# A change to a kernel

A Trainium2 kernel in Tile. Each change is traced through the code before it is run; then its result is given, and at the end why.

## The inputs

From the reference program:

~~~python
D_MODEL = 1024
BATCH = 1
SEQ = 512
DEPTH = 2
DEC_BATCH = 8
DEC_SEQ = 1
PAST_LEN = 2048
PAGE_SIZE = 128
N_META = 16
N_A_LAYERS = DEPTH // 2
N_B_LAYERS = DEPTH - N_A_LAYERS
SSM_EXPAND = 2
D_INNER = SSM_EXPAND * D_MODEL
SSM_HEAD_DIM = 64
SSM_HEADS = D_INNER // SSM_HEAD_DIM
SSM_GROUPS = 4
SSM_HEADS_PER_GROUP = SSM_HEADS // SSM_GROUPS
SSM_STATE = 128
D_CONV = 4
CONV_DIM = D_INNER + 2 * SSM_GROUPS * SSM_STATE
IN_PROJ_DIM = 2 * D_INNER + 2 * SSM_GROUPS * SSM_STATE + SSM_HEADS
SSD_CHUNK = 128
DIFF_HEADS = 8
DIFF_QK_DIM = 64
DIFF_V_DIM = 2 * DIFF_QK_DIM
ROT_DIM = DIFF_QK_DIM // 4
ROPE_THETA = 500000.0
Q_BLOCK = 128
D_FF = ((8 * D_MODEL + 3 * 256 - 1) // (3 * 256)) * 256
DEEPNORM_ALPHA = (2 * DEPTH) ** 0.25
DEEPNORM_BETA = (8 * DEPTH) ** -0.25
NORM_EPS = 1e-5
kernel_name = "yoco_mamba2_diffattn_decoder_step"
~~~

## The kernel

This version passes the check below. Parts that the changes do not touch are left out, as marked.

~~~python
import heapq
import math
from contextlib import ExitStack
import numpy as np
import concourse.bass as bass
import concourse.tile as tile
from concourse import mybir
F32 = mybir.dt.float32
F32R = mybir.dt.float32r
BF16 = mybir.dt.bfloat16
I32 = mybir.dt.int32
AF = mybir.ActivationFunctionType
# ... lines 13 to 16 left out
P = 128
T = 536
NPR = 528
# ... lines 20 to 37 left out
def bc(ap, axis, n):
    a = [list(x) for x in ap.ap]
    a.insert(axis, [0, n])
    return bass.AP(tensor=ap.tensor, offset=ap.offset, ap=a)
# ... lines 42 to 81 left out
        self.busy = False
class Kernel:
    def __init__(self, tc, ins, outs):
        self.tc, self.nc = tc, tc.nc
        self.i, self.o = ins, outs
        self.S = Sched()
        self.S.tc = tc
    def mmr(self, out, l, r, start, stop):
        self.S.t += max(r.free_size(), 256) / 2400.0
        return self.nc.tensor.matmul(out, lhsT=l, rhs=r, start=start, stop=stop)
    def mmf(self, out, l, r, start=True, stop=True, share=1):
        self.S.t += max(4 * r.free_size() / 2400.0, 0.21) / share
        return self.nc.tensor.matmul(out, lhsT=l, rhs=r, start=start, stop=stop)
    def tr(self, out, in_, n):
        self.S.t += 0.11
        return self.nc.tensor.transpose(out, in_, self.ident[:n, :n])
    def ps(self, tag):
        return self.pp.tile([P, 512], F32, tag=tag, name="ps_" + tag)
    def gps(self):
        t = self.ps("g%d" % (self.gi % self.gn))
        self.gi += 1
        return t
    def wplan(self):
        i = self.i
        q = []
        def add(name, m, k0, k1):
            q.append((name, m, k0, k1))
        add("w_dt", 0, 0, 8)
        for m in XBC + list(range(16)):
            add("w_in", m, 0, 8)
        def groups(*gs):
            for g in gs:
                for name, m, parts in g:
                    for k0, k1 in parts:
                        add(name, m, k0, k1)
        groups(*[[("w_out", m, ((8, 16), (0, 8)))] for m in range(8)])
        for l in range(2):
            if l == 1:
                for h in range(8):
                    for w in ("w_k", "w_v", "w_q"):
                        add(w, h, 0, 8)
                for m in range(8):
                    add("w_o", m, 0, 6)
                for m in (0, 4):
                    add("w_o", m, 6, 8)
            for part in range(2):
                for j in range(11):
                    add("w_gate%d" % l, part * 11 + j, 0, 8)
                    add("w_up%d" % l, part * 11 + j, 0, 8)
                for m in range(8):
                    add("w_down%d" % l, m, part * 11, part * 11 + 6)
                    add("w_down%d" % l, m, part * 11 + 6, part * 11 + 11)
        self.wq = q
        self.wload = 0
        self.wsplit = 0
        self.wnext = 0
        self.wt = {}
    def wensure(self, load, split):
        nc = self.nc
        while self.wload < min(load, len(self.wq)):
            name, m, k0, k1 = self.wq[self.wload]
            n = k1 - k0
            mw = 32 if name == "w_dt" else P
            raw = self.wpool.tile([P, 8, P], F32, tag="raw", name="raw", bufs=3)
            if n == 2:
                n = 8
                src = self.i[name][m:m + 4][:, :, k0:k1, :].rearrange("m p k c -> p m (k c)")
                nc.scalar.dma_start(out=raw.rearrange("p (m k) c -> p m (k c)", k=2), in_=src)
            else:
                nc.scalar.dma_start(out=raw[:, :n, :mw], in_=self.i[name][m][:, k0:k1, :])
            self.wt[self.wload] = (raw, n, mw)
            self.wload += 1
        while self.wsplit < min(split, len(self.wq)):
            raw, n, mw = self.wt[self.wsplit]
            hi = self.wpool.tile([P, 8, P], F32R, tag="whi", name="whi", bufs=4)
            lo = self.wpool.tile([P, 8, P], F32R, tag="wlo", name="wlo", bufs=4)
            r = raw[:, :n, :mw]
            nc.scalar.copy(hi[:, :n, :mw], r)
            eng = self.lo_engine()
            eng.tensor_tensor(out=lo[:, :n, :mw], in0=r, in1=hi[:, :n, :mw].bitcast(F32), op=ALU.subtract)
# ... lines 162 to 168 stand in the diff
        i = self.wnext
        self.wnext += n
        self.wensure(i + n, i + n)
        out = [self.wt.pop(i + j) for j in range(n)]
        return out
    def wahead(self, n):
        self.wensure(self.wnext + max(n, 3), self.wnext + n)
    def unit(self, ps, chunks, xk, cols, m=P):
        c0, n = cols
        k = 0
        tot = sum(c[2] for c in chunks)
        for hi, lo, kc, mw in chunks:
            for j in range(kc):
                xh, xl = xk(k)
                xh, xl = xh[:, c0:c0 + n], xl[:, c0:c0 + n]
                self.mmr(ps[:m, :n], hi[:, j, :mw], xh, k == 0, False)
                self.mmr(ps[:m, :n], hi[:, j, :mw], xl, False, False)
                self.mmr(ps[:m, :n], lo[:, j, :mw], xh, False, k == tot - 1)
                k += 1
                if j % 2 == 1:
                    self.S.pump()
        self.S.pump()
    def split(self, hi, lo, x):
        self.nc.scalar.copy(hi, x)
        self.nc.vector.tensor_tensor(out=lo, in0=x, in1=hi.bitcast(F32), op=ALU.subtract)
    def ln_shift(self, m, tv, c0, n):
        V, A = self.nc.vector, self.nc.scalar
        kv = self.stat[0][:, c0:c0 + n]
        if m == 0:
            pk = self.ps(self.lnps[0])
            self.mmf(pk[:, :n], self.ones, tv)
            A.activation(kv, pk[:, :n], AF.Copy, scale=1.0 / P)
        V.tensor_tensor(out=tv, in0=tv, in1=kv, op=ALU.subtract)
    def ln_sum(self, m, tv, c0, n, fast):
        V, A, G = self.nc.vector, self.nc.scalar, self.nc.gpsimd
        sv, qv = (x[:, c0:c0 + n] for x in self.stat[1:])
        E = V if fast else G
        if m == 0:
            A.activation(qv, tv, AF.Square)
            G.tensor_scalar(out=sv, in0=tv, scalar1=1.0, scalar2=0.0, op0=ALU.mult, op1=ALU.add)
        else:
            sq = self.sp.tile([P, 268], F32, tag="sg", name="ln_sq", bufs=2)
            A.activation(sq[:, :n], tv, AF.Square)
            (V if fast == 2 else G).tensor_tensor(out=sv, in0=sv, in1=tv, op=ALU.add)
            E.tensor_tensor(out=qv, in0=qv, in1=sq[:, :n], op=ALU.add)
    def ln(self, t3, s2, q2, li, n, hilo=None, xf_out=None, after=None):
        nc = self.nc
        V, A, G = nc.vector, nc.scalar, nc.gpsimd
        yield 0.9
        pm, pv = (self.ps("c"), self.ps("d")) if n == 8 else (self.ps(self.lnps[0]), self.ps(self.lnps[1]))
        self.mmf(pm[:, :n], self.ones, s2)
        self.mmf(pv[:, :n], self.ones, q2)
        md = self.sp.tile([P, LNW], F32, tag="ln_md", name="ln_md")[:, :n]
        rs = self.sp.tile([P, LNW], F32, tag="ln_rs", name="ln_rs")[:, :n]
        mdi = A.activation(md, pm[:, :n], AF.Copy, scale=1.0 / 1024)
        A.activation(rs, pm[:, :n], AF.Square, scale=1.0 / 1024)
        V.scalar_tensor_tensor(out=rs, in0=pv[:, :n], scalar=1.0 / 1024, in1=rs, op0=ALU.mult, op1=ALU.subtract)
        V.tensor_scalar(out=rs, in0=rs, scalar1=0.0, scalar2=None, op0=ALU.max)
        self.rsqrt(rs, rs, 1.0, mdi)
        for k in range(8):
            if k % 2 == 0:
                t2 = t3[:, k:k + 2, :]
                (G if k >= 4 and n > 8 and not self.tight(li) else V).tensor_tensor(
                    out=t2, in0=t2, in1=bc(md, 1, 2), op=ALU.subtract)
                V.tensor_tensor(out=t2, in0=t2, in1=bc(rs, 1, 2), op=ALU.mult)
            w, b = self.lnw[:, li, k:k + 1], self.lnb[:, li, k:k + 1]
            if hilo is not None:
                hi, lo = hilo(k)
                A.activation(hi, t3[:, k, :], AF.Identity, bias=b, scale=w)
            if xf_out is not None:
                xf = xf_out(k)
            else:
                xf = self.sp.tile([P, LNW], F32, tag="lx", name="ln_xf", bufs=2)[:, :n]
            if (hilo is None and k % 2 == 0) or (self.tight(li) and k in KACT):
                A.activation(xf, t3[:, k, :], AF.Identity, bias=b, scale=w)
            else:
                E1 = V if self.tight(li) else G
                E1.tensor_scalar(out=xf, in0=t3[:, k, :], scalar1=w, scalar2=b, op0=ALU.mult, op1=ALU.add)
            if hilo is not None:
                (V if k % 2 == 0 or self.tight(li) else G).tensor_tensor(out=lo, in0=xf, in1=hi.bitcast(F32), op=ALU.subtract)
# ... lines 249 to 254 left out
    def rsqrt(self, out, in_, scale, after=None):
        A = self.nc.scalar
        p = out.partition_size()
        l = A.activation(out, in_, AF.Ln, bias=self.eps[:p, :], scale=scale)
        e = A.activation(out, out, AF.Exp, scale=-0.5)
# ... lines 260 to 268 left out
    def build(self):
        nc, tc = self.nc, self.tc
        with ExitStack() as ctx:
            self.cp = ctx.enter_context(tc.tile_pool(name="const", bufs=1))
            self.wpool = ctx.enter_context(tc.tile_pool(name="wts", bufs=1))
            self.rp = ctx.enter_context(tc.tile_pool(name="regions", bufs=1))
            self.dp = ctx.enter_context(tc.tile_pool(name="scratch", bufs=1, space=DRAM))
            self.pp = ctx.enter_context(tc.tile_pool(name="psum", bufs=1, space=PSUM))
            self.gi, self.gn = 0, 3
            self.lnps = "ab"
            self.lastexp = None
            self.phase = "mixer"
            self.wplan()
            self.consts()
            with tc.tile_pool(name="mixer", bufs=1, side="right") as mp:
                self.mp = mp
                self.mixer()
            with tc.tile_pool(name="rest", bufs=1, side="right") as sp:
                self.sp = sp
                self.rest()
    def region(self, tag, shape, dt, name):
        if tag == "dA":
            return self.sp.tile(shape, dt, tag=tag, name=name)
        return self.rp.tile(shape, dt, tag=tag, name=name)
    def consts(self):
        nc, i = self.nc, self.i
        cp = self.cp
        def load(name, shape, dt=F32):
            t = cp.tile(shape, dt, name="c_" + name, tag="c_" + name)
            self.later.append((t, i[name]))
            return t
        self.later = []
        self.ident = load("ident", [P, P])
        self.ones = cp.tile([P, P], F32, name="ones", tag="ones")
        nc.gpsimd.memset(self.ones, 1.0)
        self.eps = cp.tile([P, 1], F32, name="eps", tag="eps")
        nc.gpsimd.memset(self.eps, EPS)
        self.lnw = load("ln_w", [P, 4, 8])
        self.lnb = load("ln_b", [P, 4, 8])
        self.pt = cp.tile([1, P], I32, name="pt", tag="pt")
        self.later.append((self.pt, i["page_table"]))
    def mixer(self):
        nc, S, i, mp = self.nc, self.S, self.i, self.mp
        V, A, G = nc.vector, nc.scalar, nc.gpsimd
        xf = self.region("R2", [P, 8, T], F32, "xf")
        self.wensure(1, 0)
        for k in range(0, 8, 2):
            (nc.sync if k % 4 == 0 else nc.scalar).dma_start(out=xf[:, k:k + 2, :], in_=i["xT"][:, k:k + 2, :])
        self.xhi = self.region("R0", [P, 8, T], F32R, "xhi")
        self.xlo = self.region("R1", [P, 8, T], F32R, "xlo")
        self.wensure(3, 1)
        for k in range(8):
            self.split(self.xhi[:, k, :], self.xlo[:, k, :], xf[:, k, :])
        for t_, s_ in self.later:
            nc.sync.dma_start(out=t_, in_=s_)
        def load(name, shape):
            t = mp.tile(shape, F32, name="m_" + name, tag="m_" + name)
            nc.sync.dma_start(out=t, in_=i[name])
            return t
        self.cw = load("conv_w", [P, 24, 4])
        self.cb = load("conv_b", [P, 24])
        cst = mp.tile([P, 24, 3, 8], F32, name="cst", tag="raw", bufs=2)
        nc.sync.dma_start(out=cst, in_=i["state_conv"])
        self.tri = load("tri_le", [P, P])
        self.trig = load("tri_gt", [P, P])
        self.nw = load("norm_w", [P, 16])
        self.rmask = load("rowmask", [P, 2])
        self.Dc = mp.tile([P, 16], F32, name="Dc", tag="Dc")
        d = i["D"]
        for h2 in range(2):
            nc.sync.dma_start(out=self.Dc[64 * h2:64 * h2 + 64, :],
                                in_=bass.AP(tensor=d.tensor, offset=d.offset + h2, ap=[[0, 64], [2, 16]]))
        dtb = mp.tile([P, 32], F32, name="dtb", tag="dtb")
        alb = mp.tile([P, 32], F32, name="alb", tag="alb")
        for t, nm in ((dtb, "dt_bias"), (alb, "A_log")):
            s = i[nm]
            nc.sync.dma_start(out=t, in_=bass.AP(tensor=s.tensor, offset=s.offset, ap=[[0, P], [1, 32]]))
        self.cpre = mp.tile([P, 24, 8], F32, name="cpre", tag="cpre")
        tmp = mp.tile([P, 24, 8], F32, name="ctmp", tag="ctmp")
        V.tensor_tensor(out=self.cpre, in0=cst[:, :, 0, :], in1=bc(self.cw[:, :, 0], 2, 8), op=ALU.mult)
# ... lines 349 to 356 stand in the diff
        self.dtT = mp.tile([32, T], F32, name="dtT", tag="t1", bufs=1)
        self.wahead(2)
        for c0, n in HM:
            ps = self.gps()
            self.unit(ps, ch, xk, (c0, n), m=32)
            A.copy(self.dtT[:, c0:c0 + n], ps[:32, :n])
        self.Bx = self.region("R4a", [P, 4, T], F32, "Bx")
        self.Cx = self.region("R4b", [P, 4, T], F32, "Cx")
        self.xs = [self.region("R2", [P, 8, T], F32, "xs0"), self.region("R3", [P, 8, T], F32, "xs1")]
        self.szE = self.region("R6", [P, 8, T], F32, "szE")
        self.sq = self.cp.tile([P, T], F32, name="sumsq", tag="sumsq")
        self.szs = mp.tile([P, 16, 8], F32, name="szs", tag="szs")
        dtg = S.spawn(self.dt_stage(dtb, alb), 1.5)
        ssd, dec = [], []
        for m in XBC:
            ch = self.wget(1)
            self.wahead(2)
# ... lines 374 to 384 stand in the diff
                prev = ssd[-1] if ssd else None
                ssd.append(self.ssd_group(ci // 4, prev))
                S.spawn(ssd[-1], 5.0)
                dec.append(self.dec_ssm(ci // 4, dec[-1] if dec else None))
                S.spawn(dec[-1], 7.0)
        yhi, ylo = {}, {}
        def part(k):
            hi, lo, j = yhi[k // 4 if k >= 8 else 0], ylo[k // 8], k % 4 if k >= 8 else k
            return hi[:, j, :], lo[:, k % 8, :]
        def split_y(k):
            y = self.xs[k // 8][:, k % 8, :]
            hi, lo = part(k)
            w = self.nw[:, k:k + 1]
            A.activation(hi, y, AF.Copy, scale=w)
            V.scalar_tensor_tensor(out=lo, in0=y, scalar=w, in1=hi.bitcast(F32), op0=ALU.mult, op1=ALU.subtract)
        for m in range(16):
            if m == MSP:
                S.finish(ssd[3])
                S.finish(dec[3])
                yhi[2] = self.region("R4a", [P, 4, T], F32R, "yhi1")
                yhi[3] = self.region("R4b", [P, 4, T], F32R, "yhi2")
                ylo[1] = self.region("R5", [P, 8, T], F32R, "ylo1")
                v = self.xs[1][:, 0:4, NPR:]
                V.tensor_tensor(out=v, in0=v, in1=self.szs[:, 8:12, :], op=ALU.mult)
                for k in range(8, 12):
                    split_y(k)
            if m >= 4 and m % 4 == 0:
                S.finish(ssd[m // 4 - 1])
                for k in range(m - 4, m):
                    self.gate(k)
            ch = self.wget(1)
            self.wahead(2)
            for c0, n in HM:
                ps = self.gps()
                self.unit(ps, ch, xk, (c0, n))
                A.activation(self.szE[:, m % 4, c0:c0 + n], ps[:, :n], AF.Silu)
            if m < 12:
                G.tensor_scalar(out=self.szs[:, m, :], in0=self.szE[:, m % 4, NPR:], scalar1=1.0, scalar2=0.0,
                                op0=ALU.mult, op1=ALU.add)
        for k in range(12, 16):
            self.gate(k, T)
            split_y(k)
        st = mp.tile([P, 16, 8], F32, name="ssq", tag="ctmp")
        v = self.xs[0][:, :, NPR:]
        V.tensor_tensor(out=v, in0=v, in1=self.szs[:, 0:8, :], op=ALU.mult)
        yhi[0] = self.region("R0", [P, 8, T], F32R, "yhi0")
        ylo[0] = self.region("R1", [P, 8, T], F32R, "ylo0")
        for k in range(8):
            split_y(k)
        for r in range(2):
# ... lines 435 to 442 stand in the diff
            ps = self.ps("a")
            self.mmf(ps[:, :n], self.ones, self.sq[:, c0:c0 + n])
            self.rsqrt(self.rrms[:, c0:c0 + n], ps[:, :n], 1.0 / 2048)
# ... lines 446 to 459 stand in the diff
        V, A, G = self.nc.vector, self.nc.scalar, self.nc.gpsimd
        y = self.xs[k // 8][:, k % 8, :n]
        V.tensor_tensor(out=y, in0=y, in1=self.szE[:, k % 4, :n], op=ALU.mult)
        y = y[:, :NPR]
        if k == 0:
            A.activation(self.sq[:, :NPR], y, AF.Square)
# ... lines 466 to 472 stand in the diff
        pt = self.ps("a")
        self.tr(pt[:16, 0:32], self.dtT[:, 0:16], 32)
        for c in range(1, 5):
            self.tr(pt[:, 32 * c:32 * c + 32], self.dtT[:, CH[c][0]:CH[c][0] + P], 32)
        self.tr(pt[:8, 160:192], self.dtT[:, NPR:T], 32)
        small = lambda nm: mp.tile([P, 6, 32], F32, name=nm, tag="dt_" + nm)
        x, dt, a = small("x"), small("dt"), small("a")
        V.memset(x, 0.0)
        for c, p in ((0, 16), (5, 8)):
            V.tensor_tensor(out=x[:p, c, :], in0=pt[:p, 32 * c:32 * c + 32], in1=dtb[:p, :], op=ALU.add)
        V.tensor_tensor(out=x[:, 1:5, :], in0=pt[:, 32:160].rearrange("p (c h) -> p c h", h=32), in1=bc(dtb, 1, 4),
                        op=ALU.add)
        A.activation(alb, alb, AF.Exp)
        e, u, r = small("e"), small("u"), small("r")
        V.scalar_tensor_tensor(out=e, in0=x, scalar=-1.0, in1=x, op0=ALU.mult, op1=ALU.min)
        A.activation(e, e, AF.Exp)
        V.tensor_scalar(out=u, in0=e, scalar1=1.0, scalar2=None, op0=ALU.add)
        A.activation(dt, u, AF.Ln)
        V.tensor_scalar(out=r, in0=u, scalar1=-1.0, scalar2=None, op0=ALU.add)
        V.tensor_tensor(out=e, in0=e, in1=r, op=ALU.subtract)
        V.reciprocal(r, u)
        V.tensor_tensor(out=e, in0=e, in1=r, op=ALU.mult)
        V.tensor_tensor(out=dt, in0=dt, in1=e, op=ALU.add)
        V.scalar_tensor_tensor(out=dt, in0=x, scalar=0.0, in1=dt, op0=ALU.max, op1=ALU.add)
        V.scalar_tensor_tensor(out=a, in0=dt, scalar=-1.0, in1=bc(alb, 1, 6), op0=ALU.mult, op1=ALU.mult)
        self.dt, self.a = dt, a
        yield 8.0
        self.acs, self.dec = mp.tile([P, 5, 32], F32, name="acs", tag="dt_x"), mp.tile([P, 5, 32], F32, name="dec", tag="dt_e")
        ar = a[:, 1:5, :].rearrange("p c h -> p (c h)")
        pb = self.ps("b")
        for s, m in ((0, self.tri), (256, self.trig)):
# ... lines 504 to 513 stand in the diff
        for c in range(4):
            self.mmf(pc[:32, P * c:P * c + P], a[:, c + 1, :], self.tri)
        V.tensor_copy(acsT[:, :16], pd[:32, :16])
        V.tensor_copy(acsT[:, 16:], pc[:32, :])
        self.scr_acs = self.dp.tile([32, NPR], F32, name="scr_acs", tag="scr_acs")
        nc.sync.dma_start(out=self.scr_acs, in_=acsT)
        yield 0.1
    def ssd_group(self, g, prev):
        nc, mp = self.nc, self.mp
        V, A, G = nc.vector, nc.scalar, nc.gpsimd
        while prev is not None and id(prev) not in self.S.done:
            yield 1.0
        xs = lambda i: self.xs[g // 2][:, 4 * (g % 2) + i, :]
        B, C = self.Bx[:, g, :], self.Cx[:, g, :]
        sc = self.scr_acs
        ab = self.region("R5", [P, 8, NPR], F32, "acsb")
        nc.sync.dma_start(out=ab, in_=bass.AP(tensor=sc.tensor, offset=sc.offset + 8 * g * NPR,
                                              ap=[[0, P], [NPR, 8], [1, NPR]]))
        E = self.szE[:, 4:8, :NPR]
        for h2 in range(2):
            nc.sync.dma_start(out=E[64 * h2:64 * h2 + 64], in_=bass.AP(
                tensor=sc.tensor, offset=sc.offset + (8 * g + h2) * NPR, ap=[[0, 64], [2 * NPR, 4], [1, NPR]]))
        yield 7.0
        A.activation(E, E, AF.Exp)
        tot = mp.tile([P, 8, 5], F32, tag="tot", name="tot", bufs=2)
        A.activation(tot, ab[:, :, 15:NPR:128], AF.Exp)
        Sp = None
        v8 = lambda ap: ap.rearrange("p (h d) -> p h d", d=64)
        for c, (c0, n) in enumerate(CH):
            hs = slice(8 * g, 8 * g + 8)
            pa, pb = self.ps("a"), self.ps("b")
            for i in range(4):
                self.tr(pa[:n, P * i:P * i + P], xs(i)[:, c0:c0 + n], P)
            self.tr(pb[:n, P:2 * P], B[:, c0:c0 + n], P)
            self.mmf(pb[:n, :n], B[:, c0:c0 + n], C[:, c0:c0 + n])
            Xdt = mp.tile([P, 512], F32, tag="Xdt", name="Xdt", bufs=1)
            Xde = mp.tile([P, 512], F32, tag="Xde", name="Xde", bufs=1)
            Bt = mp.tile([P, P], F32, tag="Bt", name="Bt", bufs=1)
# ... lines 552 to 569 stand in the diff
                self.mmf(yd[64 * (h % 2):64 * (h % 2) + 64, h // 2, :n], Xdt[:n, 64 * h:64 * h + 64], L[:n, h, :])
            if c > 0:
# ... lines 572 to 586 stand in the diff
                V.tensor_tensor(out=Sn, in0=Sn, in1=pst, op=ALU.add)
            else:
# ... lines 589 to 594 stand in the diff
        V, A, G = nc.vector, nc.scalar, nc.gpsimd
        if g == 0:
            self.scr_rows = self.dp.tile([8, 2080], F32, name="scr_rows", tag="scr_rows")
            dAr = mp.tile([8, 32], F32, name="dAr", tag="dt_u")
            A.activation(dAr, self.a[:8, 5, :], AF.Exp)
            nc.gpsimd.dma_start(out=self.scr_rows[:, 2048:], in_=dAr)
        scr = self.scr_rows
        while prev is not None and id(prev) not in self.S.done:
            yield 1.0
        xs = self.xs[g // 2][:, 4 * (g % 2):4 * (g % 2) + 4, NPR:]
        v8 = lambda ap: ap.rearrange("p (h d) -> p h d", d=64)
        pa = self.ps("e")
        for j in range(4):
            self.tr(pa[:8, P * j:P * j + P], xs[:, j, :], P)
        rows = mp.tile([8, 512], F32, name="rows", tag="dx", bufs=2)
        V.tensor_tensor(out=v8(rows), in0=v8(pa[:8, :]), in1=bc(self.dt[:8, 5, 8 * g:8 * g + 8], 2, 64), op=ALU.mult)
        nc.gpsimd.dma_start(out=scr[:, 512 * g:512 * g + 512], in_=rows)
        if g == 0:
            self.dA = mp.tile([P, 8, 32], F32, name="dA", tag="dA")
            nc.gpsimd.dma_start(out=self.dA, in_=bass.AP(tensor=scr.tensor, offset=scr.offset + 2048,
                                                         ap=[[0, P], [2080, 8], [1, 32]]))
        ysum = mp.tile([P, 512], F32, name="ysum", tag="ysum")
        yield 4.0
        for bq in range(2):
            sts = []
            for j in range(4):
                b = 4 * bq + j
                st = mp.tile([P, 512], F32, tag="st", name="st", bufs=5)
                dx = mp.tile([P, 512], F32, tag="dx", name="dx", bufs=2)
# ... lines 624 to 630 stand in the diff
                sts.append(st)
                yield 2.5
            pe = self.ps("e")
            for j in range(4):
                self.mmf(pe[32 * j:32 * j + 32, :], self.Cx[:, g, T - 32:T], sts[j], share=4)
            mk = self.rmask[:, bq:bq + 1]
            if bq == 0:
                V.tensor_scalar(out=ysum, in0=pe, scalar1=mk, scalar2=None, op0=ALU.mult)
            else:
                V.scalar_tensor_tensor(out=ysum, in0=pe, scalar=mk, in1=ysum, op0=ALU.mult, op1=ALU.add)
        yield 1.5
        pa = self.ps("e")
        for j in range(4):
            self.tr(pa[:, P * j:P * j + P], ysum[:, P * j:P * j + P], P)
        tmp = mp.tile([P, 4, 8], F32, name="ytmp", tag="ytmp")
        V.tensor_tensor(out=tmp, in0=xs, in1=bc(self.Dc[:, 4 * g:4 * g + 4], 2, 8), op=ALU.mult)
        yv = bass.AP(tensor=pa.tensor, offset=pa.offset + 24, ap=[list(pa.ap[0]), [P, 4], [4, 2], [33, 4]])
        V.tensor_tensor(out=xs.rearrange("p i (q j) -> p i q j", j=4), in0=tmp.rearrange("p i (q j) -> p i q j", j=4),
                        in1=yv, op=ALU.add)
        yield 0.5
    def rest(self):
        nc, S, i, sp = self.nc, self.S, self.i, self.sp
        V, A, G = nc.vector, nc.scalar, nc.gpsimd
        self.stat = [sp.tile([P, T], F32, name="st" + x, tag="st" + x) for x in "ksq"]
        t = self.region("R6", [P, 8, T], F32, "t0")
        nc.sync.dma_start(out=t, in_=i["xT"])
        x1h = self.region("R2", [P, 8, T], F32R, "x1hi")
        x1l = self.region("R3", [P, 8, T], F32R, "x1lo")
        self.xs1 = sp.tile([P, 8, 32], F32, name="xs1", tag="xs1")
        G.memset(self.xs1, 0.0)
        def evac_out(m, ps, c0, n):
            tv = t[:, m, c0:c0 + n]
            u = sp.tile([P, 268], F32, tag="sg", name="u", bufs=2)[:, :n]
            V.tensor_tensor(out=u, in0=ps[:, :n], in1=self.rrms[:, c0:c0 + n], op=ALU.mult)
            V.scalar_tensor_tensor(out=tv, in0=tv, scalar=ALPHA, in1=u, op0=ALU.mult, op1=ALU.add)
            self.ln_shift(m, tv, c0, n)
            self.ln_sum(m, tv, c0, n, 2 * (m == 7))
        def ln0(hf, c0, n):
            after = None if hf == 0 else lambda k, xf: V.tensor_copy(self.xs1[:, k, :8], xf[:, NPR - c0:NPR - c0 + 8])
            return self.lnp(t, 0, c0, n, hilo=lambda k: (x1h[:, k, c0:c0 + n], x1l[:, k, c0:c0 + n]), after=after)
        gens = self.proj([[(m, 2)] for m in range(6)] + [[(6, 2), (7, 2)]], self.yk, HM, evac_out, ln0)
        self.phase = "ffn"
        self.early_get = self.early_loads()
        x1k = lambda k: (x1h[:, k, :], x1l[:, k, :])
        x2 = {}
        def start_early():
            self.early_gen = S.spawn(self.early(), 0.0)
        def mk_x2():
            x2["h"] = self.region("R0", [P, 8, T], F32R, "x2hi")
            x2["l"] = self.region("R1", [P, 8, T], F32R, "x2lo")
        def lnf0(hf, c0, n):
            if hf == 0:
                mk_x2()
            return self.lnp(t2[0], 1, c0, n, hilo=lambda k: (x2["h"][:, k, c0:c0 + n], x2["l"][:, k, c0:c0 + n]))
        t2 = [None]
        def mk_t0():
            t2[0] = self.region("R6", [P, 8, T], F32, "t1")
            return t2[0]
        gens = self.ffn(x1k, HF, mk_t0, lnf0, gens, after_first=start_early)
        S.finish(self.early_gen)
        self.attention(x2, gens)
        x3 = [self.region("R2", [P, 8, T], F32R, "x3hi"), self.region("R6", [P, 8, T], F32R, "x3lo")]
        gens = self.out_norm(x2, x3)
        x3k = lambda k: (x3[0][:, k, :], x3[1][:, k, :])
        t4 = [None]
        def mk_t4():
            t4[0] = self.region("R0", [P, 8, T], F32, "t4")
            return t4[0]
        def lny(hf, c0, n):
            yf = self.region("R3" if hf == 0 else "R1", [P, 8, n], F32, "yf%d" % hf)
            def after(k, xf):
                if k % 2 == 1:
                    nc.sync.dma_start(out=self.o["y"][:, k - 1:k + 1, c0 - 16:c0 - 16 + n], in_=yf[:, k - 1:k + 1, :])
            return self.lnp(t4[0], 3, c0, n, xf_out=lambda k: yf[:, k, :], after=after)
        gens = self.ffn(x3k, HL, mk_t4, lny, gens, regs=("R5", "dA"))
        for g in gens:
            S.finish(g)
    def resid(self, tv, xh, xl, ps):
        V = self.nc.vector
        V.scalar_tensor_tensor(out=tv, in0=xh.bitcast(F32), scalar=ALPHA, in1=ps, op0=ALU.mult, op1=ALU.add)
        V.scalar_tensor_tensor(out=tv, in0=xl.bitcast(F32), scalar=ALPHA, in1=tv, op0=ALU.mult, op1=ALU.add)
# ... lines 712 to 729 left out
        V, A = nc.vector, nc.scalar
# ... lines 731 to 781 left out
    def early_loads(self):
        nc, i, sp = self.nc, self.i, self.sp
        self.r5 = self.region("R5", [P, 4, 1024], F32, "r5")
        self.dd = sp.tile([P, 4, 1024], F32, name="dd", tag="dA")
# ... lines 786 to 793 left out
        st = {"load": 0, "use": 0}
        def load(upto):
            while st["load"] < min(upto, len(plan)):
                w, m, nm, k = plan[st["load"]]
                nc.sync.dma_start(out=slots[st["load"] % 4][:, :nm, :],
                                  in_=i[w][m:m + nm][:, :, k:k + 2, :].rearrange("m p k c -> p m (k c)"))
                st["load"] += 1
        def get():
            load(st["use"] + 3)
            d = slots[st["use"] % 4]
            st["use"] += 1
# ... lines 805 to 807 left out
        return st, get
    def early(self):
        nc, S, i, sp = self.nc, self.S, self.i, self.sp
        V, A, G = nc.vector, nc.scalar, nc.gpsimd
        st, get = self.early_get
        def block8(nm, nk, xk, pace=3.2, after=None):
# ... lines 814 to 825 left out
            A.copy(r[:16 * nm, :256], ps[:16 * nm, :256])
            st["row"] = r
        def tblock(nm):
            ps = self.ps("b")
            n = 16 * nm
            for u in range(2):
                self.tr(ps[:, P * u:P * u + n], st["row"][:n, P * u:P * u + P], n)
# ... lines 833 to 855 left out
        sq = sp.tile([P, 8, 8], F32, name="esq", tag="d_ob", bufs=1)
        pk = self.ps("c")
        self.mmf(pk[:, :8], self.ones, ts[:, 0, :])
        A.activation(ss[:, 0, :], pk[:, :8], AF.Copy, scale=1.0 / P)
        V.tensor_tensor(out=ts, in0=ts, in1=bc(ss[:, 0, :], 1, 8), op=ALU.subtract)
        A.activation(sq, ts, AF.Square)
        V.reduce_sum(ss[:, 0, :], ts.rearrange("p k b -> p b k"), axis=AX)
        V.reduce_sum(ss[:, 1, :], sq.rearrange("p k b -> p b k"), axis=AX)
# ... lines 864 to 875 left out
        V.tensor_copy(qr, st["row"][:, :256])
# ... lines 877 to 879 left out
        cs, sn = bc(rot[:, 0, :], 1, 4), bc(rot[:, 1, :], 1, 4)
        V.tensor_tensor(out=tm[:, 0], in0=x1v, in1=cs, op=ALU.mult)
        V.tensor_tensor(out=tm[:, 1], in0=x2v, in1=sn, op=ALU.mult)
        V.tensor_tensor(out=tm[:, 2], in0=x2v, in1=cs, op=ALU.mult)
        V.tensor_tensor(out=tm[:, 3], in0=x1v, in1=sn, op=ALU.mult)
        V.tensor_tensor(out=x1v, in0=tm[:, 0], in1=tm[:, 1], op=ALU.subtract)
        V.tensor_tensor(out=x2v, in0=tm[:, 2], in1=tm[:, 3], op=ALU.add)
# ... lines 887 to 897 left out
    def decode(self):
        nc, S, i, sp = self.nc, self.S, self.i, self.sp
        V, A, G = nc.vector, nc.scalar, nc.gpsimd
# ... lines 901 to 917 left out
        for n in range(N + VL + 1):
# ... lines 919 to 930 left out
            if n < N:
                kt = kslot[n % 3]
                G.tensor_tensor(out=kt, in0=kt, in1=qslot[b % 2], op=ALU.mult)
# ... lines 934 to 948 left out
    def dec_softmax(self, b, sc):
        nc, sp = self.nc, self.sp
        V, A = nc.vector, nc.scalar
# ... lines 952 to 960 left out
        V.tensor_scalar(out=dg, in0=self.ident[:16, :16], scalar1=m1, scalar2=None, op0=ALU.mult)
# ... lines 962 to 965 left out
        V.tensor_tensor(out=s3, in0=s3, in1=bc(self.Mb[:, b, :], 1, 16), op=ALU.subtract)
        A.activation(sc[:, :256], sc[:, :256], AF.Exp, scale=0.125)
# ... lines 968 to 971 left out
    def dec_out(self, b, pe):
        sp = self.sp
        V, A = self.nc.vector, self.nc.scalar
        ob = sp.tile([P, 256], F32, tag="d_ob", name="d_ob", bufs=1)
        A.copy(ob, pe[:, :256])
# ... lines 977 to 982 left out
    def attention(self, x2, gens):
        nc, S, i, sp = self.nc, self.S, self.i, self.sp
        V, A, G = nc.vector, nc.scalar, nc.gpsimd
        self.gn = 2
        self.gi = 0
        self.phase = "attn"
# ... lines 989 to 1014 left out
        V.tensor_tensor(out=lv[:, 0:4:2, :], in0=lv[:, 0:4:2, :], in1=lv[:, 1:4:2, :], op=ALU.mult)
        V.reduce_sum(l2, lv[:, 0:4:2, :], axis=AX)
        A.activation(l2, l2, AF.Exp)
        self.nlam = sp.tile([P, 1], F32, name="nlam", tag="nlam")
        V.tensor_tensor(out=self.nlam, in0=l2[:, 1:2], in1=l2[:, 0:1], op=ALU.subtract)
        V.tensor_scalar(out=self.nlam, in0=self.nlam, scalar1=-LAM0, scalar2=None, op0=ALU.add)
        self.subw = sp.tile([P, 1], F32, name="subw", tag="subw")
        nc.sync.dma_start(out=self.subw, in_=i["subln_w"])
        V.tensor_scalar(out=self.subw, in0=self.subw, scalar1=1.0 - LAM0, scalar2=None, op0=ALU.mult)
# ... lines 1024 to 1026 left out
        A.copy(kz.rearrange("p s a b c -> p (s a b c)"), nz)
# ... lines 1028 to 1037 left out
        def kvq(h, wi, ch, hf):
# ... lines 1039 to 1041 left out
            A.copy((self.kf, self.vf, self.qf)[wi][h % 2][:, c0:c0 + n], ps[:, :n])
        for h in range(8):
            if h == 0:
                chs = [self.wget(1) for _ in range(3)]
                for hf in range(2):
                    S.finish(gens[hf])
                    if hf == 1:
                        for k in range(8):
                            A.copy(x2["h"][:, k, NPR:], self.xs2[:, k, :8])
                            V.tensor_tensor(out=x2["l"][:, k, NPR:], in0=self.xs2[:, k, :8],
                                            in1=x2["h"][:, k, NPR:].bitcast(F32), op=ALU.subtract)
# ... lines 1053 to 1065 left out
    def out_norm(self, x2, x3):
        nc, S = self.nc, self.S
        V, A = nc.vector, nc.scalar
# ... lines 1069 to 1071 left out
        self.olo = self.region("dA", [P, 8, T], F32R, "olo")
# ... lines 1073 to 1091 left out
        self.phase = "ffn"
# ... lines 1093 to 1096 left out
        for hf, (c0, n) in enumerate(HL):
# ... lines 1098 to 1110 left out
        V = self.nc.vector
        for c0, n in halves:
# ... lines 1113 to 1122 left out
    def head(self, h):
        nc, S, i, sp = self.nc, self.S, self.i, self.sp
        V, A, G = nc.vector, nc.scalar, nc.gpsimd
# ... lines 1126 to 1135 left out
        for d, s in ((self.qsm, qf), (self.ksm, kf), (self.vsm, vf)):
            G.tensor_scalar(out=d[:, h, :], in0=s[:, NPR:], scalar1=1.0, scalar2=0.0, op0=ALU.mult, op1=ALU.add)
        kz = self.kz[s2]
        for c in range(2):
            r = slice(64 * c, 64 * c + 64)
            A.copy(kz[r, :, c, :], khl[r, :, 512:NPR].bitcast(F32))
# ... lines 1142 to 1146 left out
        A.copy(vtok, pd)
        A.copy(vmeta[:16, :], pc[:16, :P])
# ... lines 1149 to 1155 left out
        def maps(b):
# ... lines 1157 to 1183 left out
            for c in range(2):
                A.activation(pw[:, c, :n1], pt[c][:, :n1], AF.Exp, bias=m[:, c:c + 1], scale=0.125,
                             accum_out=sm[:, c:c + 1])
                if px is not None:
                    A.activation(pw[:, c, 512:nk], pxv[:, c, :], AF.Exp, bias=m[:, c:c + 1], scale=0.125,
# ... lines 1189 to 1198 left out
        def values(b):
# ... lines 1200 to 1207 left out
            A.copy(wt[:, :nk - 16], pd[:, :nk - 16])
            A.copy(wtm[:16, :], pm[:16, :])
# ... lines 1210 to 1214 left out
            A.copy(ob[:, P * b:P * b + P], ov)
# ... lines 1216 to 1231 left out
        V.tensor_tensor(out=ss, in0=ss, in1=s0, op=ALU.add)
        A.activation(rs, ss, AF.Ln, scale=1.0 / 128)
        A.activation(rs, rs, AF.Exp, scale=-0.5)
        o3 = ob[:, 0:512].rearrange("p (b d) -> p b d", d=P)
        V.tensor_tensor(out=o3, in0=o3, in1=bc(rs, 2, P), op=ALU.mult)
# ... lines 1237 to 1240 left out
        if h < 6:
            A.activation(self.oF[:, h, 16:NPR], pd, AF.Copy, scale=self.subw)
# ... lines 1243 to 1247 left out
    def split_w(self, hi, lo, x):
        self.nc.scalar.activation(hi, x, AF.Copy, scale=self.subw)
        self.nc.vector.scalar_tensor_tensor(out=lo, in0=x, scalar=self.subw, in1=hi.bitcast(F32), op0=ALU.mult,
                                            op1=ALU.subtract)
    def dec_final(self):
        nc, sp = self.nc, self.sp
        V, A = nc.vector, nc.scalar
# ... lines 1255 to 1260 left out
        V.tensor_tensor(out=prv, in0=self.qsm, in1=self.ksm, op=ALU.mult)
# ... lines 1262 to 1268 left out
        V.tensor_tensor(out=m2, in0=self.Mb, in1=sn, op=ALU.max)
        V.tensor_tensor(out=eM, in0=self.Mb, in1=m2, op=ALU.subtract)
        V.tensor_tensor(out=eN, in0=sn, in1=m2, op=ALU.subtract)
        A.activation(eM, eM, AF.Exp, scale=0.125)
        A.activation(eN, eN, AF.Exp, scale=0.125)
        V.tensor_tensor(out=self.Sb, in0=self.Sb, in1=eM, op=ALU.mult)
        V.tensor_tensor(out=self.Sb, in0=self.Sb, in1=eN, op=ALU.add)
        V.reciprocal(self.Sb, self.Sb)
        V.tensor_tensor(out=self.oT, in0=self.oT, in1=eM, op=ALU.mult)
# ... lines 1278 to 1280 left out
        V.tensor_tensor(out=self.oT, in0=self.oT, in1=eN, op=ALU.add)
        V.tensor_tensor(out=self.oT, in0=self.oT, in1=self.Sb, op=ALU.mult)
        o = pr[:, :, 0:8]
        V.scalar_tensor_tensor(out=o, in0=bh(self.oT)[:, :, :, 1], scalar=self.nlam, in1=bh(self.oT)[:, :, :, 0],
                               op0=ALU.mult, op1=ALU.add)
        sq = m2[:, :, 0:8]
        V.tensor_tensor(out=sq, in0=o, in1=o, op=ALU.mult)
        yield 0.5
        pc = self.ps("c")
        self.mmf(pc[:, 0:64], self.ones, sq)
        rs = eM[:, :, 0:8]
        self.rsqrt(rs, pc[:, 0:64].rearrange("p (b h) -> p b h", h=8), 1.0 / 128)
        V.tensor_tensor(out=o, in0=o, in1=rs, op=ALU.mult)
# ... lines 1294 to 1356 left out
OUTS = {"y": (P, 8, 520), "k": (8, P, T), "v": (8, P, T), "ssm_p": (P, 2048), "conv_p": (P, 24, 3),
        "ssm_s": (8, P, 2048), "conv_s": (P, 24, 3, 8)}
# ... lines 1359 to 1366 left out
def unpack(r):
# ... lines 1368 to 1371 left out
    cs = g["conv_s"].transpose(3, 2, 1, 0).reshape(8, 3, 3072)
    cp = g["conv_p"].transpose(2, 1, 0).reshape(3, 3072)
# ... lines 1374 to 1386 left out
~~~

## The check

Each version is built for the chip and then run in the instruction-level simulator with its race detector on. The run must end, and the outputs must be finite and agree with the reference within bounds. A version can fail by a data race, a semaphore race, a deadlock, NaN or inf, wrong values, a read of memory that it has not written, or a refusal by the build. The simulator fills memory that was never written with NaN and refuses most reads of bytes that still belong to an earlier tile. Tile gives a tile its slot at its first write; tiles of one tag take their slots in the order in which the code first writes them, while other ready work may be reordered; a deadlock over slots is found when the kernel is built. The race detector takes semaphore waits and drains, with what follows from them, as order. Queue order serves between TensorE's matmuls and transposes, except in the row-tile case below; on another engine it does not order a compute instruction's write after an earlier compute instruction's read, whatever the distance. It also counts as data races, when nothing orders them, two engines on one PSUM bank and 32-partition quadrant, reads included; two matmuls from different row tiles of one tiling mode into one bank and quadrant; and two Pool instructions in which different Q7 cores both read or both write the same 16 partitions, the cores being counted from each operand's start partition. A wait on an engine's compute instruction covers its earlier compute instructions. Most reads of SBUF or PSUM bytes last written under another tensor's name are refused, padding included.

## Change 1, to the kernel above

~~~diff
--- before.py
+++ after.py
@@ -162,7 +162,7 @@
             self.wt[self.wsplit] = (hi, lo, n, mw)
             self.wsplit += 1
     def lo_engine(self):
-        if self.phase in ("mixer", "attn") and self.wsplit > 3:
+        if self.phase == "attn":
             return self.nc.gpsimd
         return self.nc.vector
     def wget(self, n):
@@ -349,8 +349,7 @@
         for k in (1, 2):
             V.tensor_tensor(out=tmp, in0=cst[:, :, k, :], in1=bc(self.cw[:, :, k], 2, 8), op=ALU.mult)
             V.tensor_tensor(out=self.cpre, in0=self.cpre, in1=tmp, op=ALU.add)
-        self.cvp = mp.tile([P, 24, 3], F32, name="cvp", tag="cvp")
-        self.cvs = mp.tile([P, 24, 8], F32, name="cvs", tag="ctmp")
+        self.cv = mp.tile([P, 24, 11], F32, name="cv", tag="cv")
         nc.sync.dma_start(out=self.o["conv_s"][:, :, 0:2, :], in_=i["state_conv"][:, :, 1:3, :])
         xk = lambda k: (self.xhi[:, k, :], self.xlo[:, k, :])
         ch = self.wget(1)
@@ -374,11 +373,14 @@
             ci = m - 16
             raw = mp.tile([P, T + 3], F32, tag="raw", name="raw", bufs=2)
             G.memset(raw[:, 0:3], 0.0)
+            dst = (self.Bx if ci < 20 else self.Cx)[:, ci % 4, :] if ci >= 16 else self.xs[ci // 8][:, ci % 8, :]
             for c0, n in HM:
                 ps = self.gps()
                 self.unit(ps, ch, xk, (c0, n))
                 A.copy(raw[:, 3 + c0:3 + c0 + n], ps[:, :n])
-            dst = (self.Bx if ci < 20 else self.Cx)[:, ci % 4, :] if ci >= 16 else self.xs[ci // 8][:, ci % 8, :]
+                A.activation(dst[:, c0:c0 + n], ps[:, :n], AF.Identity, bias=self.cb[:, ci:ci + 1],
+                             scale=self.cw[:, ci, 3:4])
+            A.copy(self.cv[:, ci, :], ps[:, 257:268])
             S.spawn(self.conv(ci, raw, dst), 0.3)
             if ci < 16 and ci % 4 == 3:
                 S.finish(dtg)
@@ -435,8 +437,8 @@
             v = self.xs[r][:, :, NPR:]
             V.tensor_tensor(out=st[:, 8 * r:8 * r + 8, :], in0=v, in1=v, op=ALU.mult)
         V.reduce_sum(self.sq[:, NPR:], st.rearrange("p a b -> p b a"), axis=AX)
-        nc.sync.dma_start(out=self.o["conv_p"], in_=self.cvp)
-        nc.sync.dma_start(out=self.o["conv_s"][:, :, 2, :], in_=self.cvs)
+        nc.sync.dma_start(out=self.o["conv_p"], in_=self.cv[:, :, 0:3])
+        nc.sync.dma_start(out=self.o["conv_s"][:, :, 2, :], in_=self.cv[:, :, 3:])
         self.yk = lambda k: part((k + 8) % 16)
         self.rrms = self.sq
         for c0, n in HM:
@@ -446,14 +448,10 @@
     def conv(self, ci, raw, dst):
         V, A, G = self.nc.vector, self.nc.scalar, self.nc.gpsimd
         w = self.cw
-        V.tensor_scalar(out=dst, in0=raw[:, 3:], scalar1=w[:, ci, 3:4], scalar2=self.cb[:, ci:ci + 1],
-                        op0=ALU.mult, op1=ALU.add)
         for k in (2, 1, 0):
             V.scalar_tensor_tensor(out=dst[:, :NPR], in0=raw[:, k:k + NPR], scalar=w[:, ci, k:k + 1],
                                    in1=dst[:, :NPR], op0=ALU.mult, op1=ALU.add)
         V.tensor_tensor(out=dst[:, NPR:], in0=dst[:, NPR:], in1=self.cpre[:, ci, :], op=ALU.add)
-        for o, s in ((self.cvp[:, ci, :], raw[:, NPR:NPR + 3]), (self.cvs[:, ci, :], raw[:, 3 + NPR:])):
-            G.tensor_scalar(out=o, in0=s, scalar1=1.0, scalar2=0.0, op0=ALU.mult, op1=ALU.add)
         yield 4.0
         A.activation(dst, dst, AF.Silu)
     def gate(self, k, n=NPR):
@@ -466,7 +464,7 @@
         else:
             t = self.mp.tile([P, NPR], F32, tag="t1", name="gsq", bufs=1)
             A.activation(t, y, AF.Square)
-            G.tensor_tensor(out=self.sq[:, :NPR], in0=self.sq[:, :NPR], in1=t, op=ALU.add)
+            V.tensor_tensor(out=self.sq[:, :NPR], in0=self.sq[:, :NPR], in1=t, op=ALU.add)
     def dt_stage(self, dtb, alb):
         nc, mp = self.nc, self.mp
         V, A = nc.vector, nc.scalar
@@ -504,10 +502,12 @@
             self.mmf(pb[:, s + 32:s + 160], m, ar)
             self.mmf(pb[:16, s:s + 32], m[:16, :16], a[:16, 0, :])
         v3 = lambda ap: ap.rearrange("p (c h) -> p c h", h=32)
-        V.tensor_copy(self.acs[:, 1:5, :], v3(pb[:, 32:160]))
-        V.tensor_copy(self.acs[:16, 0, :], pb[:16, 0:32])
+        A.copy(self.acs[:, 1:5, :], v3(pb[:, 32:160]))
+        A.copy(self.acs[:16, 0, :], pb[:16, 0:32])
         A.activation(self.dec[:, 1:5, :], v3(pb[:, 288:416]), AF.Exp)
         A.activation(self.dec[:16, 0, :], pb[:16, 256:288], AF.Exp)
+        V.tensor_tensor(out=self.dec[:, 1:5, :], in0=self.dec[:, 1:5, :], in1=self.dt[:, 1:5, :], op=ALU.mult)
+        V.tensor_tensor(out=self.dec[:16, 0, :], in0=self.dec[:16, 0, :], in1=self.dt[:16, 0, :], op=ALU.mult)
         acsT = mp.tile([32, NPR], F32, name="acsT", tag="t1", bufs=1)
         pc, pd = self.ps("c"), self.ps("d")
         self.mmf(pd[:32, :16], a[:16, 0, :], self.tri[:16, :16])
@@ -552,18 +552,18 @@
             CBm = mp.tile([P, P], F32, tag="CBm", name="CBm", bufs=1)
             L = ab[:, :, c0:c0 + n]
             for h in range(8):
-                V.tensor_scalar(out=L[:n, h, :], in0=ab[:n, h, c0:c0 + n], scalar1=self.acs[:n, c, 8 * g + h:8 * g + h + 1],
-                                scalar2=0.0, op0=ALU.subtract, op1=ALU.min)
+                A.activation(L[:n, h, :], ab[:n, h, c0:c0 + n], AF.Relu, scale=-1.0,
+                             bias=self.acs[:n, c, 8 * g + h:8 * g + h + 1])
+            A.activation(L[:n, :, :], L[:n, :, :], AF.Exp, scale=-1.0)
+            A.copy(Bt[:n, :], pb[:n, P:2 * P])
             V.tensor_tensor(out=v8(Xdt[:n, :]), in0=v8(pa[:n, :]), in1=bc(self.dt[:n, c, hs], 2, 64), op=ALU.mult)
-            G.tensor_tensor(out=v8(Xde[:n, :]), in0=v8(Xdt[:n, :]), in1=bc(self.dec[:n, c, hs], 2, 64), op=ALU.mult)
-            A.copy(Bt[:n, :], pb[:n, P:2 * P])
             V.tensor_tensor(out=CBm[:n, :n], in0=pb[:n, :n], in1=self.tri[:n, :n], op=ALU.mult)
-            A.activation(L[:n, :, :], L[:n, :, :], AF.Exp)
+            V.tensor_tensor(out=v8(Xde[:n, :]), in0=v8(pa[:n, :]), in1=bc(self.dec[:n, c, hs], 2, 64), op=ALU.mult)
             yield 2.0
             V.tensor_tensor(out=L[:n, :, :], in0=L[:n, :, :], in1=bc(CBm[:n, :n], 1, 8), op=ALU.mult)
             Sn = mp.tile([P, 512], F32, tag="S", name="S", bufs=2)
             if c > 0:
-                G.tensor_tensor(out=v8(Sn), in0=v8(Sp), in1=bc(tot[:, :, c], 2, 64), op=ALU.mult)
+                V.tensor_tensor(out=v8(Sn), in0=v8(Sp), in1=bc(tot[:, :, c], 2, 64), op=ALU.mult)
             yield 2.0
             yd = self.ps("c").rearrange("p (i l) -> p i l", l=P)
             for h in range(8):
@@ -572,15 +572,11 @@
                 yo = self.ps("d").rearrange("p (i l) -> p i l", l=P)
                 for i in range(4):
                     self.mmf(yo[:, i, :n], Sp[:, P * i:P * i + P], C[:, c0:c0 + n])
-                t1 = mp.tile([P, 4, P], F32, tag="t1", name="t1", bufs=1)
-                V.tensor_tensor(out=t1, in0=yo, in1=E[:, :, c0:c0 + n], op=ALU.mult)
-                V.tensor_tensor(out=t1, in0=t1, in1=yd, op=ALU.add)
+                y = E[:, :, c0:c0 + n]
+                V.tensor_tensor(out=y, in0=yo, in1=y, op=ALU.mult)
+                V.tensor_tensor(out=y, in0=y, in1=yd, op=ALU.add)
             else:
-                t1 = yd[:, :, :n]
-            for i in range(4):
-                x = xs(i)[:, c0:c0 + n]
-                V.scalar_tensor_tensor(out=x, in0=x, scalar=self.Dc[:, 4 * g + i:4 * g + i + 1], in1=t1[:, i, :],
-                                       op0=ALU.mult, op1=ALU.add)
+                A.copy(E[:, :, :n], yd[:, :, :n])
             pst = self.ps("d")
             self.mmf(pst, Bt[:n, :], Xde[:n, :])
             if c > 0:
@@ -589,6 +585,10 @@
                 V.tensor_copy(Sn, pst)
             Sp = Sn
             yield 1.0
+        for i in range(4):
+            x = xs(i)[:, :NPR]
+            V.scalar_tensor_tensor(out=x, in0=x, scalar=self.Dc[:, 4 * g + i:4 * g + i + 1], in1=E[:, i, :],
+                                   op0=ALU.mult, op1=ALU.add)
         nc.sync.dma_start(out=self.o["ssm_p"][:, 512 * g:512 * g + 512], in_=Sp)
     def dec_ssm(self, g, prev):
         nc, mp, i = self.nc, self.mp, self.i
@@ -624,7 +624,7 @@
                 nc.sync.dma_start(out=st, in_=i["state_ssm"][b][:, 512 * g:512 * g + 512])
                 nc.sync.dma_start(out=dx, in_=bass.AP(tensor=scr.tensor, offset=scr.offset + b * 2080 + 512 * g,
                                                       ap=[[0, P], [1, 512]]))
-                G.tensor_tensor(out=v8(st), in0=v8(st), in1=bc(self.dA[:, b, 8 * g:8 * g + 8], 2, 64), op=ALU.mult)
+                V.tensor_tensor(out=v8(st), in0=v8(st), in1=bc(self.dA[:, b, 8 * g:8 * g + 8], 2, 64), op=ALU.mult)
                 V.scalar_tensor_tensor(out=st, in0=dx, scalar=self.Bx[:, g, NPR + b:NPR + b + 1], in1=st,
                                        op0=ALU.mult, op1=ALU.add)
                 nc.gpsimd.dma_start(out=self.o["ssm_s"][b][:, 512 * g:512 * g + 512], in_=st)
~~~

### Trace

1. The hunks, in order.
- `lo_engine`: in the mixer the weight low-part subtraction goes to VectorE; only "attn" keeps GpSimd.
- `cvp` and `cvs` (tags `cvp`, `ctmp`) become one tile `cv` [P,24,11], tag `cv`.
- Convolution loop: `dst` is computed earlier and filled from PSUM by ScalarE (w3·x + b); `cv[:, ci, :]` is copied from `ps[:, 257:268]`.
- Output DMAs read `cv[:, :, 0:3]` and `cv[:, :, 3:]`.
- `conv` loses its first tap and the two Pool copies.
- `gate`: the sum into `sq` moves from Pool to VectorE.
- `dt_stage`: `acs` is copied by ScalarE; `dec` is multiplied by `dt`.
- `ssd_group`: decay by Relu then Exp(-x); `Xde` from `pa`; `Sn` on VectorE; y is accumulated in `E` (szE[:, 4:8]) in place of the `t1` tile; the D term moves after the chunk loop.
- `dec_ssm`: the state scaling moves to VectorE.

2. `lo_engine`. Operands are `raw` in SBUF and `hi` bitcast to F32, output F32R. The same call on VectorE already ran for the first splits of the mixer and in "ffn". Slots of `whi`/`wlo` are unaffected. Closed.

3. `cv` indices. Which columns should it hold? The old `cvp` was `raw[:, 528:531]`, and raw column 3+j is x[j], so x[525..527]. The old `cvs` was `raw[:, 531:539]`, so x[528..535]. Together these are the last 11 of T = 536. `HM` is in left-out lines, but it gives two halves (`ln0` takes `hf` 0 or otherwise, and `evac_out` uses a 268-wide tile for n columns), and 2·268 = 536, so the second half is (268, 268). x[525] is then ps column 257 and x[535] is 267. The slice 257:268 has 11 columns, equal to the shape of `cv[:, ci, :]`. After the loop `ps` names the second half's tile. It is fully written by `unit` over columns 0..267, and no other `gps()` call intervenes, since the printed generators take tags a to e. Correct.

4. `cv` coverage and DMA. ci runs over the 24 values of `XBC` minus 16 (list left out), the same set that filled `cvp`/`cvs` before. Indices 16..19 go to Bx, 20..23 to Cx and 0..15 to xs, and every one passes the new copy. Out shapes [P,24,3] and [P,24,8] match the DRAM sides, with a contiguous last dim in SBUF; about 3072 runs per DMA over the engines is far below 65,535 each. `ctmp` now has `tmp` and then `ssq`, one after the other. Closed.

5. Direct write of `dst`. ScalarE reads PSUM and writes SBUF F32; bias `cb[:, ci:ci+1]` and scale `cw[:, ci, 3:4]` are [P,1] operands, loaded by DMA before. The Trainium skill gives func(scale·in + bias), so dst = w3·x + b, the old first line of `conv`. Both halves cover columns 0..535 before `S.spawn(self.conv(...))`, so the in-place taps see written bytes. Taps read raw[:, k:k+528], at most column 529; the memset gives 0..2 and the copies the rest.

6. Can the earlier first write of `dst` deadlock a slot? xs0 shares R2 with `xf`, whose readers are the splits at the start of `mixer`, emitted earlier. xs1 (R3), Bx and Cx (R4a, R4b) are first users there. No wait on later code arises. `raw` keeps bufs=2 and the spawn points; `S.t` advances by matmuls and none are added or removed. Closed.

7. Arithmetic in `dt_stage`. `dec` is exp(suffix)·dt, written over [:, 1:5] and [:16, 0] only, the ranges ScalarE has just written; `self.dt` is set before the yield. `Xde = pa·dec` equals the old (pa·dt)·exp. Only `pa` is PSUM, so the one-PSUM-input rule holds. `acs` and `dec` take the slots of `x` and `e`, whose last reads precede them in code. Closed.

8. Decay. Relu(-ab + acs) = max(acs-ab, 0), and Exp with scale -1 gives exp(min(ab-acs, 0)), as before. The bias is `acs[:n, c, ...]`; for c = 0, n = 16, only written partitions are read. `tot` reads `ab` columns 15, 143, ..., 527 before the loop, ahead of the in-place overwrite. Values stay at most 1, so overflow is absent.

9. `E` as accumulator. After the DMA and Exp, E holds exp(acs). For c = 0: `A.copy(E[:, :, :n], yd[:, :, :n])`, n = 16; nothing needs E there, since the first chunk has no incoming state. For c = 1, columns 16..143: y = yo·E, then y + yd. For c = 4, columns 400..527 likewise. Each later chunk's exponentials are read just once, before overwrite, at identical element addresses. After the loop all 528 columns hold y.

10. The late D term. Do transposes now see changed xs? Each chunk transposes its own columns, which were updated only after use before; now xs stays raw until the loop ends. `dec_ssm` uses only columns NPR and up. `gate(k)` runs after `S.finish(ssd[m // 4 - 1])`, and that generator contains the new tail. The next group's DMA into E follows `id(prev) not in self.S.done`, so it is traced after the tail's reads. `gate` itself uses szE[:, 0:4], disjoint from 4:8. Closed.

11. PSUM and synchronization. `yo` and `pst` share tag d; both reads involving `yo`/`yd` are emitted before `pst`'s first matmul. ScalarE reads `pb` for `Bt` and VectorE for `CBm`, in one bank, which Tile serializes. VectorE in-place updates of `st`, `E` and `sq` are traced dependencies, given waits. Xdt, Xde, Bt and CBm change their order across tags, not within one.

12. Does the space fit? `cv` is 1056 B against 288. Regions: six of 17152 plus two of 8576 = 120064. Weights: 11·4096 = 45056. Constants seen: 512+512+32+128+128+512+2144 = 3968. Mixer: cw 384, cb 96, raw 4608, tri and trig 1024, nw 64, rmask 32, Dc 64, dtb and alb 256, cpre 768, ctmp 768, t1 2144, szs 512, six dt tags 4608, tot 320, Xdt and Xde 4096, Bt and CBm 1024, S 4096, st 10240, dx 4096, dA 1024, ysum 2048, ytmp 128, cv 1056: 43456. The sum is 212544. The Trainium skill's SBUF page gives about 208 KiB usable. That leaves a few hundred bytes. Left-out lines of `rest` could enlarge a region or a constant, so this closes only on what is printed.

13. Removing `t1` from the loop leaves tag `t1` to `dtT`, `acsT` and `gsq`, written in that order with reads complete in code order; `gate` first runs after `ssd[0]`. The scaling in `dec_ssm` has both inputs in SBUF from partition 0, legal on VectorE.

14. Forecast: no fault found. The riskiest new access is the in-place use of E, closed by `y = E[:, :, c0:c0 + n]` being read in the product before it is replaced, and by the wait on `prev`. The remaining doubt is the margin of a few hundred bytes, which would show as a build refusal.

Verdict before the run: it passes the check (chance of passing: 83 in 100).

### Result

The version passed the check. It also gave the right result on a Trainium2 chip.

## Why change 1 passed

A near version produced NaN or inf:

~~~text
NonfiniteError: dt.float32@acsb_741_set+1600:[[4224, 128], [1, 128]]_acted has 179 nonfinite elements, 1.092529296875%
~~~

From that version to this one:

~~~diff
--- before.py
+++ after.py
@@ -503,6 +503,6 @@
             self.mmf(pb[:16, s:s + 32], m[:16, :16], a[:16, 0, :])
         v3 = lambda ap: ap.rearrange("p (c h) -> p c h", h=32)
-        A.activation(self.acs[:, 1:5, :], v3(pb[:, 32:160]), AF.Copy, scale=-1.0)
-        A.activation(self.acs[:16, 0, :], pb[:16, 0:32], AF.Copy, scale=-1.0)
+        A.copy(self.acs[:, 1:5, :], v3(pb[:, 32:160]))
+        A.copy(self.acs[:16, 0, :], pb[:16, 0:32])
         A.activation(self.dec[:, 1:5, :], v3(pb[:, 288:416]), AF.Exp)
         A.activation(self.dec[:16, 0, :], pb[:16, 256:288], AF.Exp)
@@ -553,5 +553,7 @@
             L = ab[:, :, c0:c0 + n]
             for h in range(8):
-                A.activation(L[:n, h, :], ab[:n, h, c0:c0 + n], AF.Exp, bias=self.acs[:n, c, 8 * g + h:8 * g + h + 1])
+                A.activation(L[:n, h, :], ab[:n, h, c0:c0 + n], AF.Relu, scale=-1.0,
+                             bias=self.acs[:n, c, 8 * g + h:8 * g + h + 1])
+            A.activation(L[:n, :, :], L[:n, :, :], AF.Exp, scale=-1.0)
             A.copy(Bt[:n, :], pb[:n, P:2 * P])
             V.tensor_tensor(out=v8(Xdt[:n, :]), in0=v8(pa[:n, :]), in1=bc(self.dt[:n, c, hs], 2, 64), op=ALU.mult)
@@ -559,6 +561,5 @@
             V.tensor_tensor(out=v8(Xde[:n, :]), in0=v8(pa[:n, :]), in1=bc(self.dec[:n, c, hs], 2, 64), op=ALU.mult)
             yield 2.0
-            V.scalar_tensor_tensor(out=L[:n, :, :], in0=L[:n, :, :], scalar=1.0, in1=bc(CBm[:n, :n], 1, 8),
-                                   op0=ALU.min, op1=ALU.mult)
+            V.tensor_tensor(out=L[:n, :, :], in0=L[:n, :, :], in1=bc(CBm[:n, :n], 1, 8), op=ALU.mult)
             Sn = mp.tile([P, 512], F32, tag="S", name="S", bufs=2)
             if c > 0:
~~~

The easiest place to break was the in-place decay on `ab`. For row s and column l of a chunk the wanted factor is exp(acs_l − acs_s). `acs` falls along the chunk, so the masked entries l < s have positive exponents that can overflow fp32.

The passing code takes `AF.Relu` with `scale=-1.0` and bias `self.acs`, giving max(acs_s − acs_l, 0). It then applies `AF.Exp` with `scale=-1.0`, so every factor is at most 1. `CBm`, multiplied by `self.tri`, then zeroes the masked entries.

The near version stored −acs and applied `AF.Exp` directly. Its bound, `op0=ALU.min` with 1.0, came only in the later VectorE instruction. The message names `acsb` at +1600: 3·528 + 16, so head 3 of a group, chunk 1, over 128 × 128 elements. Of 16384, 179 are nonfinite, which is 1.0925%.

The deciding rule comes from the message: an activation result is itself tested for nonfinite values, so a later clamp is too late. The late `min` would likely have turned +inf into 1, and the mask would then have made it 0; no chip run of that version is shown.

The other delicate reuse, `E`, holds because chunk 0 needs no exponentials and each later chunk's are read in `V.tensor_tensor(out=y, in0=yo, in1=y, op=ALU.mult)` as they are replaced.

The trace in hindsight. The forecast was right. Step 8 decided the risk that the near version shows: it derived exp(min(ab-acs, 0)) and "Values stay at most 1, so overflow is absent." Steps 9 and 10 close the reuse of `E` and the late D term. The sums recount: 120064 + 45056 + 3968 + 43456 = 212544, leaving a few hundred bytes of about 208 KiB. The pass settles the doubt of steps 12 and 14 that left-out lines might enlarge a region past the limit. Step 3 inferred the halves of 268 because `HM` is not printed, and step 4 took the 24 values of `XBC` from left-out lines; the correct outputs bear both out.

To carry over. When a masked exponential moves to another engine, check that its exponent is bounded before `Exp` on the masked entries too; here a clamp or mask in a later instruction came after the nonfinite check.
